# A change to a kernel

A Trainium2 kernel in Tile. Each change is traced through the code before it is run; then its result is given, and at the end why.

## The inputs

From the reference program:

~~~python
D_MODEL = 1024
BATCH = 1
SEQ = 512
DEPTH = 1
N_HEADS_A = 8
HEAD_DIM_A = 64
N_IDX_HEADS = 16
IDX_DIM = 64
TOPK_MAX = 256
N_HEADS_B = 8
QK_NOPE_DIM = 64
QK_ROPE_DIM = 32
V_DIM_B = 64
Q_LORA = 384
KV_LORA = 256
D_MIX = N_HEADS_A * HEAD_DIM_A + N_HEADS_B * V_DIM_B
D_FF = 2816
ROPE_THETA = 10000.0
EPS = 1e-6
Q_BLOCK = 128
PROJ_SIZES = (
    N_HEADS_A * HEAD_DIM_A,
    HEAD_DIM_A,
    HEAD_DIM_A,
    N_IDX_HEADS * IDX_DIM,
    IDX_DIM,
    N_IDX_HEADS,
    Q_LORA,
    KV_LORA,
    QK_ROPE_DIM,
)
D_PROJ = sum(PROJ_SIZES)
CTX_LEN = 256
GRID_W = 64
D_CONV = 1024
CONV_W = 3
N_Q_HEADS = 8
N_KV_HEADS = 2
HEAD_DIM = 128
GROUP = N_Q_HEADS // N_KV_HEADS
N_MOD = 9
Q_W = N_Q_HEADS * HEAD_DIM
KV_W = N_KV_HEADS * HEAD_DIM
PIECE_WIDTHS = (D_CONV, D_CONV, D_CONV, Q_W, KV_W, KV_W, 2 * D_MODEL)
D_IN = int(sum(PIECE_WIDTHS))
SPLITS = tuple(int(s) for s in np.cumsum(PIECE_WIDTHS)[:-1])
_drawn_inputs = setup_inputs
def setup_inputs(seed=0):
    out = dict(first_inputs(seed))
    for name, value in second_inputs(seed + 1).items():
        if name != "x":
            out[name + "_2"] = value
    return out
def setup_inputs(seed=0):
    import zlib
    import numpy as np
    out = dict(_drawn_inputs(seed))
    spreads = {}
    factors = {'g_q_lat': 5.279,
     'g_kv_lat': 3.717,
     'ctx_2': 8.0,
     'c_ctx_2': 3.475,
     'b_mod_2': 2.702,
     'norm1_g_2': 3.57,
     'norm3_g_2': 3.589,
     'q_norm_g_2': 8.0,
     'k_norm_g_2': 8.0}
    for name, (base, spread) in spreads.items():
        noise = np.random.default_rng([zlib.crc32(name.encode()), seed]).standard_normal(out[name].shape)
        drawn = base * np.exp(spread * noise) if base else spread * noise
        out[name] = __import__('jax').numpy.asarray(drawn.astype(out[name].dtype))
    for name, factor in factors.items():
        out[name] = (out[name] * factor).astype(out[name].dtype)
    return out
~~~

## The kernel

This version passes the check below. Parts that the changes do not touch are left out, as marked.

~~~python
import numpy as np
import concourse.bass as bass
import concourse.bacc as bacc
import concourse.tile as tile
from concourse import mybir
from concourse.bass_utils import run_bass_kernel_spmd
F32 = mybir.dt.float32
F32R = mybir.dt.float32r
AF = mybir.ActivationFunctionType
OP = mybir.AluOpType
AX = mybir.AxisListType
PS = bass.MemoryType.PSUM
D = 1024
S = 512
C = 256
KT = 8
FF = 22
EPS = 1e-6
NEG = -1e30
LOW = -3e38
GONE = -3.4e38
THETA = 10000.0
CH = 8
PARTS1 = [11, 11]
PARTS2 = [8, 7, 7]
VEC = {}
# ... lines 27 to 33 left out
NVEC = _n
TABLES = ["ca", "sa", "ck", "sk", "cb", "sb", "cx", "sx"]
def tables():
    def ang(pos, dim_exp):
        inv = (THETA ** (-dim_exp)).astype(np.float32)
        return (pos.astype(np.float32)[None, :] * inv[:, None]).astype(np.float32)
    def cs(a):
        a = a.astype(np.float64)
        return np.cos(a).astype(np.float32), np.sin(a).astype(np.float32)
# ... lines 43 to 49 left out
    for a in (np.tile(a64, (4, 1)), k, np.tile(a32, (8, 1)), np.tile(ax, (2, 1))):
        out += list(cs(a))
    return np.ascontiguousarray(np.stack(out))
def blocks(w):
    k, f = w.shape
    return w.reshape(k // 128, 128, f // 128, 128).transpose(2, 0, 1, 3)
def pack(i):
    out = []
    n = [0]
    def add(b):
        b = b.reshape(-1, 128, 128)
        out.append(b)
        n[0] += len(b)
    def align(m):
        r = -n[0] % m
        if r:
            add(np.zeros((r, 128, 128), np.float32))
    def cols(w, idx):
        idx = np.asarray(idx)
        g = w[:, np.maximum(idx, 0)]
        if (idx < 0).any():
            g = np.where(idx >= 0, g, np.float32(0))
        return g
    def ffn(gate, up, down, parts, twice=False):
        g, u, d = blocks(gate), blocks(up), blocks(down)
        f0 = 0
        for n, p in enumerate(parts):
            f = f0
            if n == 0:
                for _ in range(2 if twice else 1):
                    add(np.stack([g[0], u[0], g[1], u[1]], 1))
                f = 2
            for f in range(f, f0 + p):
                add(g[f])
                add(u[f])
            for _ in range(2 if twice and n == len(parts) - 1 else 1):
                for m in range(KT):
                    add(d[m, f0:f0 + p])
            f0 += p
        align(CH)
    R = lambda a, m: list(range(a, a + m))
    ffn(i["w1_gate"][0], i["w1_up"][0], i["w1_down"][0], PARTS1)
    w = i["w_in"][0]
    qa, ka, va, qi, ki, wi, cq, ckv, kr = [int(v) for v in np.cumsum([0, 512, 64, 64, 1024, 64, 16, 384, 256])]
    for e in range(2):
        add(blocks(cols(w, R(ki + 32 * e, 32) + R(ka + 32 * e, 32) + R(kr + 16 * e, 16)
                        + ([-1] * 16 if e else R(wi, 16)) + R(va + 32 * e, 32))))
    def pairs(base, m):
        for p in range(m):
            for e in range(2):
                add(blocks(cols(w, sum([R(base + 64 * (4 * p + h) + 32 * e, 32) for h in range(4)], []))))
    pairs(qi, 4)
    add(blocks(w[:, cq:cq + 384]))
    add(blocks(w[:, ckv:ckv + 256]))
    wi_ = i["w_in"][0]
    def qaproj(p, e):
        add(blocks(cols(wi_, sum([R(qa + 64 * (4 * p + h) + 32 * e, 32) for h in range(4)], []))))
# ... lines 107 to 110 left out
    qaproj(0, 1)
    wkv = i["w_ukv"][0]
    d = blocks(i["w_out"][0])
    def mla(p):
        add(blocks(cols(w, R(96 * 2 * p, 64) + R(96 * (2 * p + 1), 64))))
        add(blocks(cols(wkv, R(128 * 2 * p, 64) + R(128 * (2 * p + 1), 64))))
        if p % 2 == 0:
            align(2)
            add(blocks(cols(wkv, sum([R(128 * (2 * p + h) + 64, 64) for h in range(4)], []))).transpose(1, 0, 2, 3))
    def wout(h, m):
        add(d[m, 4 * h:4 * h + 4])
    for t in ORDER1:
        {"mla": mla, "wout": wout, "qa": qaproj}[t[1]](*t[2:])
    align(CH)
    ffn(i["w2_gate"][0], i["w2_up"][0], i["w2_down"][0], PARTS1)
    w = i["ffn1_w_in_2"][0]
    ffn(w[:, :2816], w[:, 2816:], i["ffn1_w_out_2"][0], PARTS2, True)
    w = i["w_in_2"][0]
    q0, k0, v0, g0 = 3072, 4096, 4352, 4608
    def half(base, e):
        return sum([R(base + 128 * h + 64 * a + 32 * e, 32) for h in range(2) for a in range(2)], [])
    for _ in range(2):
        for e in range(2):
            add(blocks(cols(w, half(k0, e))))
        add(blocks(w[:, v0:v0 + 256]).transpose(1, 0, 2, 3))
    wb = blocks(w)
    for what, m, e in ORDER2:
        if what == "conv":
            add(wb[(8, 16, 0)[e] + m])
        else:
            add(blocks(cols(w, half(q0 + 256 * m, e))))
    bc, ba = blocks(i["w_branch_conv_2"][0]), blocks(i["w_branch_attn_2"][0])
    gt = g0 // 128
    for m in range(KT):
        add(wb[gt + m])
        add(bc[m])
        add(wb[gt + 8 + m])
        add(ba[m])
    add(blocks(i["w_out_2"][0]))
    w = i["ffn2_w_in_2"][0]
    ffn(w[:, :2816], w[:, 2816:], i["ffn2_w_out_2"][0], PARTS1)
    align(CH)
    a = np.concatenate(out)
    return np.ascontiguousarray(a.reshape(-1, CH, 128, 128).transpose(0, 2, 1, 3)).reshape(-1, 128, CH * 128)
ORDER1 = [(-1, "mla", 0), (-1, "qa", 1, 0), (-1, "qa", 1, 1), (0, "mla", 1), (1, "mla", 2), (2, "mla", 3)]
ORDER1 += [(10 + _m, "wout", 1, _m) for _m in range(8)] + [(99, "wout", 0, _m) for _m in range(8)]
ORDER2 = [("q", _p, _e) for _p in range(4) for _e in range(2)] + [("conv", _m, _e) for _m in range(8) for _e in range(3)]
def host(i):
    f = lambda a: np.asarray(a)
    i = {k: f(v) for k, v in i.items()}
    col = lambda a: a.reshape(-1, 128).T
    vec = np.zeros((128, NVEC), np.float32)
    def put(name, a):
        a = np.asarray(a)
        vec[:, VEC[name]:VEC[name] + a.shape[1]] = a
    for name, key in (("g_ffn1", "g_ffn1"), ("g_mix", "g_mix"), ("g_ffn2", "g_ffn2"), ("norm1", "norm1_g_2"),
                      ("norm2", "norm2_g_2"), ("norm3", "norm3_g_2"), ("b_mod", "b_mod_2"),
                      ("q_lat", "g_q_lat"), ("kv_lat", "g_kv_lat")):
        put(name, col(i[key][0]))
    put("g_final", col(i["g_final"]))
    put("final", col(i["final_g_2"]))
    for j in range(3):
        put(f"conv{j}", col(i["conv_w_2"][0, j]))
    for n in "qk":
        g = i[f"{n}_norm_g_2"][0].reshape(2, 2, 32)
        for e, c in ((0, "A"), (1, "B")):
            put(n + c, np.tile(g[:, e].reshape(64), 2)[:, None])
    return {
        "xT": np.ascontiguousarray(i["x"][0].T).reshape(KT, 128, S),
        "ctxT": np.ascontiguousarray(i["ctx_2"][0].T.reshape(4, 2, 128, C).transpose(0, 2, 1, 3)).reshape(4, 128, 2 * C),
        "W": pack(i),
        "wmod": np.ascontiguousarray(i["w_mod_2"][0].T.reshape(72, 128, 2, 512).transpose(0, 2, 1, 3)),
        "cc": np.ascontiguousarray(np.broadcast_to(
            np.stack([i["c_2"][0], i["c_ctx_2"]]).reshape(2, 2, 1, 512), (2, 2, 128, 512))),
        "vec": vec,
        "tab": tables(),
    }
def build(nc, tc, a, o, stop=None):
    from contextlib import ExitStack
    with ExitStack() as es:
        pool = lambda name, bufs, **kw: es.enter_context(tc.tile_pool(name=name, bufs=bufs, **kw))
        P = dict(c=pool("consts", 1), sm=pool("small", 6), w=pool("weights", 3), a=pool("attn", 24),
                 s=pool("slots", 58), p=pool("psum", 8, space=PS),
                 d=pool("dram", 8, space=bass.MemoryType.DRAM))
        with tc.manual_schedule(engines={mybir.EngineType.PE, mybir.EngineType.SP}):
            body(nc, tc, a, o, P, stop)
def body(nc, tc, a, o, P, stop):
    V, A, G, T, Y = nc.vector, nc.scalar, nc.gpsimd, nc.tensor, nc.sync
    cp = P["c"]
    def f32(t):
        return t.bitcast(F32)
    def slot(name, dt=F32):
        return P["s"].tile([128, 512], dt, name=name, tag="s")
    def aslot(name, dt=F32):
        return P["a"].tile([128, 512], dt, name=name, tag="a")
    def psum(name):
        return P["p"].tile([128, 512], F32, name=name, tag="p")
    def small(name, w=1):
        return P["sm"].tile([128, w], F32, name=name)
    st = {"n": 0, "lo": V}
    nch = a["W"].shape[0]
    def dma(dst, src):
        Y.dma_start(dst, src)
    raw, conv_ = {}, {}
    def parts(c):
        n = 2 if c == 0 else 1
        return [slice(i * CH * 128 // n, (i + 1) * CH * 128 // n) for i in range(n)]
    def wload(c):
        if c < nch:
            raw[c] = P["w"].tile([128, CH * 128], F32, name="wraw")
            for r in parts(c):
                dma(raw[c][:, r], a["W"][c][:, r])
    def wsplit(c):
        if c < nch:
            w = raw.pop(c)
            hi = P["w"].tile([128, CH * 128], F32R, name="whi")
            lo = P["w"].tile([128, CH * 128], F32R, name="wlo")
            for r in parts(c):
                A.activation(hi[:, r], w[:, r], AF.Copy)
                st["lo"].tensor_tensor(lo[:, r], w[:, r], f32(hi[:, r]), op=OP.subtract)
            conv_[c] = hi, lo
    def take(n):
        got = []
        for _ in range(n):
            b = st["n"]
            st["n"] += 1
            if b % CH == 0:
                c = b // CH
                conv_.pop(c - 1, None)
                wload(c + 3)
                for i in {0: (0, 1), 1: (2, 3)}.get(c, (c + 2,)):
                    wsplit(i)
            j = b % CH
            got.append(tuple(t[:, 128 * j:128 * j + 128] for t in conv_[b // CH]))
        return got
    def take_wide(n):
        b = st["n"]
        assert b % n == 0 and CH % n == 0
        take(n)
        j = b % CH
        return tuple(t[:, 128 * j:128 * (j + n)] for t in conv_[b // CH])
    def align(n):
        st["n"] += -st["n"] % n
    def mm1(p, w, act, first, last):
        (wh, wl), (h, l) = w, act
        T.matmul(p, wh, h, start=first, stop=False)
        T.matmul(p, wh, l, start=False, stop=False)
        T.matmul(p, wl, h, start=False, stop=last)
    def mm(p, ws, acts):
        n = len(acts)
        for k in range(n):
            mm1(p, ws[k], acts[k], k == 0, k == n - 1)
    def split(src, alloc=slot, lo=None, n=512, name="sp"):
        h = alloc(name + "h", F32R)
        l = alloc(name + "l", F32R)
        A.activation(h[:, :n], src, AF.Copy)
        (lo or V).tensor_tensor(l[:, :n], src, f32(h[:, :n]), op=OP.subtract)
        return h, l
    vec = cp.tile([128, NVEC], F32, name="vec")
    vc = lambda name, k=0: vec[:, VEC[name] + k:VEC[name] + k + 1]
    vcs = lambda name, w=8: vec[:, VEC[name]:VEC[name] + w]
    ones = cp.tile([128, 1], F32, name="ones")
    V.memset(ones, 1.0)
    A.activation(cp.tile([128, 1], F32, name="silu_table"), ones, AF.Silu)
# ... lines 275 to 278 left out
    def x_load(k):
        if k < KT:
            x.append(slot("x"))
            dma(x[k], a["xT"][k])
    x_load(1)
    wload(1)
    ident = cp.tile([128, 128], F32, name="ident")
    V.memset(ident, 1.0)
    G.affine_select(out=ident, in_=ident, pattern=[[1, 128]], compare_op=OP.is_equal, fill=0.0, base=0,
                    channel_multiplier=-1)
    identr = cp.tile([128, 128], F32R, name="identr")
    V.tensor_copy(identr, ident)
    half2 = cp.tile([128, 2], F32, name="half2")
# ... lines 292 to 294 left out
    mhalf = cp.tile([128, 8], F32, name="mhalf")
    G.memset(mhalf, -0.5)
    cmf = cp.tile([128, 128], F32, name="cmf")
    G.memset(cmf, 0.0)
    G.affine_select(out=cmf, in_=cmf, pattern=[[-1, 128]], compare_op=OP.is_ge, fill=NEG, base=0,
                    channel_multiplier=1)
    cmask = cp.tile([128, 128], F32R, name="cmask")
    V.tensor_copy(cmask, cmf)
    def colsum(sq, n, rhs=None):
        rhs = ones if rhs is None else rhs
        w = rhs.shape[-1]
        p = psum("ss")
        for j in range(n // 128):
            T.matmul(p[:, w * j:w * j + w], sq[:, 128 * j:128 * j + 128], rhs, start=True, stop=True)
        return p[:, :w * n // 128]
    def rstd(src, inv, post=None, base=None):
        w = src.shape[-1]
        v = small("var", 8)[:, :w]
        if base is None:
            V.tensor_scalar(v, src, inv, EPS, op0=OP.mult, op1=OP.add)
        else:
            V.scalar_tensor_tensor(v, src, inv, base, op0=OP.mult, op1=OP.add)
        y = small("rstd", 8)[:, :w]
        G.tensor_tensor(y, v, mhalf[:, :w], op=OP.pow)
        if post is not None:
            V.tensor_scalar(y, y, post, None, op0=OP.mult)
        return y
    def bcast(y, n, per=1, name="rb", alloc=slot, first=None):
        p = psum("bc")
        if per > 1:
            w = y.shape[-1]
            wide = alloc("wide")
            V.tensor_copy(wide[:, :n].rearrange("p (c d) -> p c d", c=w), y.unsqueeze(2).to_broadcast([128, w, n // w]))
        for j in range(n // 128):
            l = wide[:, 128 * j:128 * j + 128] if per > 1 else y[:, j:j + 1].to_broadcast([128, 128])
            T.matmul(p[:, 128 * j:128 * j + 128], l, ident, start=True, stop=True)
        if first is not None:
            V.tensor_tensor(first, first, p[:, :n], op=OP.mult)
        rb = alloc(name)
        A.activation(rb[:, :n], p[:, :n], AF.Copy)
        return rb
    pending, fresh = [], []
    def tick():
        for g in list(pending):
            if next(g, "end") == "end":
                pending.remove(g)
        pending.extend(fresh)
        fresh.clear()
    def later(g):
        next(g)
        fresh.append(g)
    def drain(until=lambda: not pending and not fresh):
        while not until():
            tick()
    class Squares:
        def __init__(self):
            self.acc = None
        def add(self, t, scale=None, eng=None, last=False):
            s = slot("sq")[:, :t.shape[-1]]
            if scale is None:
                A.activation(s, t, AF.Square)
            else:
                A.activation(s, t, AF.Square, scale=scale)
            if last:
                self.last = s
            elif self.acc is None:
                self.acc = s
            else:
                (eng or G).tensor_tensor(self.acc, self.acc, s, op=OP.add)
        def early(self, inv=1.0, eps=0.0):
            self.base = small("base", 4)
            V.tensor_scalar(self.base, colsum(self.acc, 512), inv, eps, op0=OP.mult, op1=OP.add)
    def gsplit1(t, gain):
        h = slot("xh", F32R)
        l = slot("xl", F32R)
        A.activation(h, t, AF.Identity, scale=gain)
        V.scalar_tensor_tensor(l, t, gain, f32(h), op0=OP.mult, op1=OP.subtract)
        return h, l
    def silu_mul(pg, pu, rb, n=512):
        s = slot("silu")[:, :n]
        if rb is not None:
            g = slot("gate")[:, :n]
            V.tensor_tensor(g, pg, rb, op=OP.mult)
            A.activation(s, g, AF.Silu)
            V.tensor_tensor(g, pu, rb, op=OP.mult)
            G.tensor_tensor(s, s, g, op=OP.mult)
        else:
            A.activation(s, pg, AF.Silu)
            V.tensor_tensor(s, pu, s, op=OP.mult)
        return s
    wm = {"n": 0}
    macc = {e: cp.tile([128, 2, w], F32, name=f"macc{e}") for e, w in ((0, 72), (1, 40))}
    def mod_side(n):
        cc = {}
        def f():
            if not cc:
                for e in range(2):
                    for h in range(2):
                        cc[e, h] = slot("cc")
                        dma(cc[e, h], a["cc"][e, h])
                        A.activation(cc[e, h], cc[e, h], AF.Silu)
            for _ in range(n):
                if wm["n"] >= 144:
                    return
                c, h = divmod(wm["n"], 2)
                wm["n"] += 1
                t = slot("wmod")
                dma(t, a["wmod"][c, h])
                for e in range(2 if c < 40 else 1):
                    j = slot("junk")
                    V.scalar_tensor_tensor(j, t, 1.0, cc[e, h], op0=OP.mult, op1=OP.mult,
                                           accum_out=macc[e][:, h, c:c + 1])
        return f
    def mod_end():
        out = []
        for e, w in ((0, 72), (1, 40)):
            m = cp.tile([128, w], F32, name=f"mod{e}")
            V.tensor_tensor(m, macc[e][:, 0, :], macc[e][:, 1, :], op=OP.add)
            V.tensor_tensor(m, m, vcs("b_mod", w), op=OP.add)
            out.append(m)
        return out
    def ffn(acts, rb, parts, down, side=None, post=None):
        for n, p in enumerate(parts):
            hs = []
            def emit(pg, pu):
                hs.append(split(silu_mul(pg, pu, rb), alloc=aslot if len(hs) < 11 else slot, lo=G, name="ff"))
                if side:
                    side()
            f0 = 0
            if n == 0:
                ps = [psum("pk") for _ in range(4)]
                for k in range(KT):
                    act = acts(k) if callable(acts) else acts[k]
                    ws = take(4)
                    for q in range(4):
                        mm1(ps[q], ws[q], act, k == 0, k == KT - 1)
                    if callable(acts):
                        acts.got.append(act)
                if callable(acts):
                    acts = acts.got
                if rb is not None:
                    rb.ss()
                f0 = 2
            for f in range(f0, p):
                pg, pu = psum("pg"), psum("pu")
                mm(pg, take(8), acts)
                if n == 0 and f == f0:
                    if rb is not None:
                        rb = rb.bc()
                    emit(*ps[:2])
                mm(pu, take(8), acts)
                if n == 0 and f == f0:
                    emit(*ps[2:])
                emit(pg, pu)
            for m in range(KT):
                pd = psum("pd")
                mm(pd, take(p), hs)
                down(m, pd)
                if post and n == len(parts) - 1:
                    post(m)
                if side:
                    side()
        align(CH)
    class Lazy:
        def __init__(self, f):
            self.f, self.got = f, []
        def __call__(self, k):
            return self.f(k)
    class Rms:
        def __init__(self, sq, n=512, inv=1.0 / D, post=None, alloc=slot):
            self.sq, self.n, self.inv, self.post, self.alloc = sq, n, inv, post, alloc
        def ss(self):
            self.y = rstd(colsum(self.sq.acc, self.n), self.inv, self.post)
        def bc(self):
            return bcast(self.y, self.n, alloc=self.alloc)[:, :self.n]
    def finish(ts):
        for k in range(KT):
            dma(o[k], ts[k])
    def down_half(m, pd):
        V.scalar_tensor_tensor(x[m], pd, 0.5, x[m], op0=OP.mult, op1=OP.add)
    class Next:
        def __init__(self, gain, keep=None):
            self.gain, self.acts, self.sq, self.keep = gain, [], Squares(), keep
        def __call__(self, m):
            self.acts.append(gsplit1(x[m], vc(self.gain, m)))
            self.sq.add(x[m], eng=V if m == KT - 1 else G)
            self.rms = Rms(self.sq)
            if self.keep is not None:
                dma(self.keep[m], x[m])
    def start_k(k):
        r = gsplit1(x[k], vc("g_ffn1", k))
        x_load(k + 2)
        if k == 0:
            wload(2)
        sq0.add(x[k])
        return r
    sq0 = Squares()
    dx1 = P["d"].tile([KT, 128, 512], F32, name="dx1", tag="dx")
    nx = Next("g_mix", dx1)
    ffn(Lazy(start_k), Rms(sq0), PARTS1, down_half, mod_side(2), nx)
    if stop == 1:
        return finish(x)
    x = [None] * KT
    acts = nx.acts
    tab = {}
    def table(name):
        if name not in tab:
            t = slot("t" + name)
            dma(t, a["tab"][TABLES.index(name)])
            tab[name] = t
        return tab[name]
    def project(tiles, acts, name="pj"):
        tick()
        p = psum(name)
        mm(p, take(tiles), acts)
        return p
    def rope(pA, pB, c, s, eng=None):
        eng = eng or G
        t = [aslot("rp") for _ in range(4)]
        V.tensor_tensor(t[0], pA, c, op=OP.mult)
        V.tensor_tensor(t[1], pB, s, op=OP.mult)
        eng.tensor_tensor(t[0], t[0], t[1], op=OP.subtract)
        V.tensor_tensor(t[2], pA, s, op=OP.mult)
        V.tensor_tensor(t[3], pB, c, op=OP.mult)
        eng.tensor_tensor(t[2], t[2], t[3], op=OP.add)
        return t[0], t[2]
    def rsplit(ab, n=512, lo=G):
        return [split(t, alloc=aslot, n=n, lo=lo, name="rs") for t in ab]
    def spill(ab, n=512):
        d = P["d"].tile([4, 128, n], F32, name="spill", tag=f"d{n}")
        for r in range(2):
            for e in range(2):
                dma(d[2 * e + r], f32(ab[r][e][:, :n]))
        return d
    tabs = ckr, skr, car, sar = [table(n) for n in ("ck", "sk", "ca", "sa")]
    pk = project(8, acts), project(8, acts)
    nx.rms.ss()
    p = [project(8, acts)]
    rb = nx.rms.bc()
    for t in tabs:
        G.tensor_tensor(t, t, rb, op=OP.mult)
    st["lo"] = G
    dk = []
    def kstack(r0):
        h = slot("ksh", F32R)
        l = slot("ksl", F32R)
        for r in range(2):
            dma(f32(h[64 * r:64 * r + 64]), dk[0][0:2, r0:r0 + 32, :])
        dma(f32(l[:64]), dk[0][2:4, r0:r0 + 32, :])
        return h, l
    ki, ka = [], []
    krs = slot("krs", F32R)
    def k_side():
        r = rsplit(rope(*pk, ckr, skr, V), lo=V)
        yield
        dk.append(spill(r))
        yield
        ki.extend(kstack(0))
        ka.extend(kstack(32))
        for r, c in enumerate((0, 2, 0)):
            dma(f32(krs[32 * r:32 * r + 32]), dk[0][c:c + 2, 64:80, :])
    vah = slot("vah", F32R).rearrange("p (j e d) -> p j e d", j=4, e=2)
    val = slot("val", F32R).rearrange("p (j e d) -> p j e d", j=4, e=2)
    wi = cp.tile([128, 4, 16], F32, name="wi")
    def v_side():
        vat = [slot("vat") for _ in range(2)]
        for e in range(2):
            V.tensor_tensor(vat[e], pk[e], rb, op=OP.mult)
        yield
        va = slot("va").rearrange("p (j d) -> p j d", j=4)
# ... lines 565 to 572 left out
        for e in range(2):
            A.activation(vah[:, :, e, :], va[:, :, :64], AF.Copy)
            G.tensor_tensor(val[:, :, e, :], va[:, :, :64], f32(vah[:, :, e, :]), op=OP.subtract)
    def stacks(d, hs):
        out = []
        for h in hs:
            t = slot("qs", F32R)
            dma(f32(t), d[:, 32 * h:32 * h + 32, :])
            out.append(t)
        return out
    def stack_logits(p, q, k, j, last=True):
        n = 128 * (j + 1)
        T.matmul(p[:, :n], q[:, 128 * j:128 * j + 128], k[0][:, :n], start=True, stop=False)
        T.matmul(p[:, :n], q[:64, 128 * j:128 * j + 128], k[1][:64, :n], start=False, stop=last)
# ... lines 587 to 591 left out
        G.affine_select(out=t[:, n:n + 128], in_=t[:, n:n + 128], pattern=[[-1, 128]], compare_op=OP.is_ge,
                        fill=LOW, base=0, channel_multiplier=1)
        score[j] = t
    qst = {}
    def index(pr, hs):
        drain(lambda: pr in qst)
        for h in hs:
            for j in range(1, 4):
                n = 128 * (j + 1)
                p = psum("pi")
                stack_logits(p, qst[pr][h], ki, j)
                r = aslot("relu")
                A.activation(r[:, :n], p[:, :n], AF.Relu)
                V.scalar_tensor_tensor(score[j][:, :n], r[:, :n], wi[:, j, 4 * pr + h:4 * pr + h + 1],
                                       score[j][:, :n], op0=OP.mult, op1=OP.add)
    def q_side(key, ab, store=qst, wait=1):
        r = rsplit(ab, lo=V)
        yield
        d = spill(r)
        for _ in range(wait):
            yield
        store[key] = stacks(d, range(4))
# ... lines 614 to 626 left out
    def latent_raw(n, idx):
        raw, sq = [], Squares()
        for i in range(n):
            p = project(8, acts)
            t = slot("lat")
            V.tensor_tensor(t, p, rb, op=OP.mult)
            sq.add(t)
            raw.append(t)
            for _ in range(idx.pop(0) if idx else 0):
                index(*heads.pop(0))
        return raw, sq
    class Latent:
        def __init__(self, raw, sq, gain, inv, post=None):
            self.raw, self.gain = raw, gain
            self.rms = Rms(sq, 512, inv, post)
        def acts(self):
            r = self.rms.bc()
            out = []
            for m, t in enumerate(self.raw):
                V.scalar_tensor_tensor(t, t, vc(self.gain, m), r, op0=OP.mult, op1=OP.mult)
                out.append(split(t, lo=G, name="lt"))
            return out
    def topk():
        for r in range(16):
            for j in range(1, 4):
                n = 128 * (j + 1)
                m8 = P["sm"].tile([128, 8], F32, name="m8")
                V.max(m8, score[j][:, :n])
                V.match_replace(out=score[j][:, :n], in_to_replace=m8, in_values=score[j][:, :n],
                                imm_value=GONE)
                yield
# ... lines 658 to 662 left out
    V.tensor_tensor(raw0[1], lkv, rb, op=OP.mult)
# ... lines 664 to 666 left out
        V.tensor_scalar(t, t, 0.125, None, op0=OP.mult)
    qas, qap = {}, []
    def qa_proj(pr, e):
        qap.append(project(8, acts))
        if e:
            later(q_side(pr, rope(*qap, car, sar), qas, 5))
            qap.clear()
# ... lines 674 to 679 left out
    def pe_side():
        r = rsplit(rope(*p, tcb, tsb, V), lo=V)
        yield
        dpe.append(spill(r))
        yield
# ... lines 685 to 687 left out
    PC = (slice(0, 128), slice(0, 256), slice(128, 512), slice(0, 512))
    PT = (0, 1, 0, 2)
    def soft(qk, mask):
# ... lines 691 to 696 left out
        for js in ((0, 2), (1,), (3,)):
# ... lines 698 to 700 left out
            for j in js:
                V.tensor_reduce(nm[:, j:j + 1], ps[j], axis=AX.X, op=OP.max, negate=True)
                A.activation(Ps[j], ps[j], AF.Exp, bias=nm[:, j:j + 1], accum_out=ssum[:, j:j + 1])
        def norm():
            ri = small("ri", 4)
            V.reciprocal(ri, ssum)
            for j in range(4):
                G.tensor_scalar(Ps[j], Ps[j], ri[:, j:j + 1], 1.0, op0=OP.mult, op1=OP.mult)
# ... lines 709 to 727 left out
    def pv(tr, vpad):
        po = psum("pO")
        for kb in (0, 1, 3, 2):
            vh, vl = vpad(kb)
            q0 = 128 * kb
            h, l = tr[kb]
            T.matmul(po[:, q0:], vh, h, start=kb == 0, stop=False, skip_group_check=True)
            T.matmul(po[:, q0:], vl, h, start=False, stop=False, skip_group_check=True)
            T.matmul(po[:, q0:], vh, l, start=False, stop=kb == 2, skip_group_check=True)
        return po
    def dmask(p, j):
        T.matmul(p, identr, masks[j][:, :128 * (j + 1)] if j else cmask, start=False, stop=True)
    def mmask(p, j):
        T.matmul(p[:, 128 * j:128 * j + 128], identr, cmask, start=False, stop=True)
    outs, mouts = [], []
    def out_half(lst, e, po):
        if e == 0:
            lst.append((slot("oh", F32R), slot("ol", F32R)))
        h, l = lst[-1]
        r = slice(64 * e, 64 * e + 64)
        A.activation(h[r], po[r], AF.Copy)
        V.tensor_tensor(l[r], po[r], f32(h[r]), op=OP.subtract)
    def dsa(h):
        drain(lambda: h // 4 in qas)
        q = qas[h // 4][h % 4]
        Ps, norm = soft(lambda p, j: stack_logits(p, q, ka, j, last=False), dmask)
        def rest(tr):
            out_half(outs, h % 2, pv(tr, lambda kb: tuple(t[:, kb].rearrange("p e d -> p (e d)")
                                                          for t in (vah, val))))
        return norm, lambda: trans(Ps), rest
    mp = {}
    def mla_proj(pr):
# ... lines 760 to 763 left out
        if pr % 2 == 0:
            align(2)
            ws = [take_wide(2), take_wide(2)]
            vs = []
            for b in range(2):
                pw = psum("pv")
                for i in range(2):
                    t0, c = 256 * b + 128 * i, slice(256 * i, 256 * i + 256)
                    for k in range(2):
                        h, l = (t[:, t0:t0 + 128] for t in kvn[k])
                        wh, wl = ws[k]
                        T.matmul(pw[:, c], h, wh, start=k == 0, stop=False)
                        T.matmul(pw[:, c], l, wh, start=False, stop=False)
# ... lines 777 to 784 left out
    qpes = {}
    def qpe_load(pr):
        if pr in qpes:
            return
        qpes[pr] = []
        for e in range(2):
            t = slot("qpe", F32R)
            hh = 16 * (2 * pr + e)
            for r, c in enumerate((0, 0, 2)):
                dma(f32(t[32 * r:32 * r + 32]), dpe[0][c:c + 2, hh:hh + 16, :])
            qpes[pr].append(t)
    def mla(hd):
        (qh, ql), (kh, kl), v = mp[hd // 2]
        drain(lambda: dpe)
        qpe_load(hd // 2)
        qpe = qpes[hd // 2]
        e = hd % 2
        r = slice(64 * e, 64 * e + 64)
        def qk(p, j):
            n = 128 * (j + 1)
            c = slice(128 * j, 128 * j + 128)
            T.matmul(p, qh[r, c], kh[r, :n], start=True, stop=False)
            T.matmul(p, ql[r, c], kh[r, :n], start=False, stop=False)
            T.matmul(p, qh[r, c], kl[r, :n], start=False, stop=False)
            T.matmul(p, qpe[e][:96, c], krs[:96, :n], start=False, stop=False)
        Ps, norm = soft(qk, mmask)
        def rest(tr):
            out_half(mouts, e, pv(tr, lambda kb: v[kb]))
        return norm, lambda: trans(Ps), rest
    nx = Next("g_ffn2")
    def wout(h, m):
        if h == 1:
            x[m] = slot("x")
            dma(x[m], dx1[m])
        pd = psum("pd")
        mm(pd, take(4), (outs, mouts)[h])
        V.tensor_tensor(x[m], pd, x[m], op=OP.add)
        if h == 0:
            nx(m)
    order = list(ORDER1)
    def fill(i):
        while order and order[0][0] <= i:
            t = order.pop(0)
            {"mla": mla_proj, "wout": wout, "qa": qa_proj}[t[1]](*t[2:])
    fill(-1)
    trs, rests, prev = {}, {}, None
    for i in range(18):
        if i == 8:
            for _ in topk():
                pass
            masks = {}
            for j in range(1, 4):
                n = 128 * (j + 1)
                masks[j] = slot("mask", F32R)
                V.tensor_scalar(masks[j][:, :n], score[j][:, :n], -3.3e38, NEG, op0=OP.is_gt, op1=OP.mult)
        if i < 16:
            norm, tf, rests[i] = mla(i) if i < 8 else dsa(i - 8)
            norm()
        fill(i)
        if i > 0 and prev:
            trs[i - 1] = prev()
        prev = tf if i < 16 else None
        if i > 1:
            rests.pop(i - 2)(trs.pop(i - 2))
        if i == 5:
            st["lo"] = V
    fill(99)
    align(CH)
    if stop == 2:
        return finish(x)
    st["lo"] = V
    md = {}
    def derive():
        ml, mc = mod_end()
        def gain(name, m, i, nm, base=None):
            t = cp.tile([128, 8], F32, name=nm)
            V.scalar_tensor_tensor(t, m[:, 8 * i:8 * i + 8], 1.0, vcs(name), op0=OP.add, op1=OP.mult)
            if base:
                V.tensor_tensor(t, t, vcs(base), op=OP.mult)
            return t
        def halved(m, i, nm):
            t = cp.tile([128, 8], F32, name=nm)
            V.tensor_scalar(t, m[:, 8 * i:8 * i + 8], 0.5, None, op0=OP.mult)
            return t
        md.update(ml=ml, mc=mc, g1c=gain("norm1", mc, 1, "g1c"), g1x=gain("norm1", ml, 1, "g1x", "g_final"),
                  g2c=gain("norm2", mc, 4, "g2c"), g2x=gain("norm2", ml, 4, "g2x"),
                  g3x=gain("norm3", ml, 7, "g3x"), h2x=halved(ml, 2, "h2x"), h2c=halved(mc, 2, "h2c"),
                  h8x=halved(ml, 8, "h8x"))
    col = lambda name, k: md[name][:, k:k + 1]
    mls = lambda i: (lambda k: md["ml"][:, 8 * i + k:8 * i + k + 1])
    mcs = lambda i: (lambda k: md["mc"][:, 8 * i + k:8 * i + k + 1])
    cx = []
    cxt = lambda k: cx[k // 2][:, 256 * (k % 2):256 * (k % 2) + 256]
    def shifted(t, shift, h, l):
        A.activation(h, t, AF.Identity, bias=shift)
        V.scalar_tensor_tensor(l, t, shift, f32(h), op0=OP.add, op1=OP.subtract)
    class Ctx:
        def __init__(self, gain, shift):
            self.gain, self.shift, self.sq = gain, shift, None
        def square(self, t):
            if self.sq is None:
                self.sq = Squares()
            self.sq.add(t, eng=V)
        def squares(self):
            sq = self.sq
            s = slot("sq")[:, :256]
            V.tensor_tensor(s, sq.acc[:, :256], sq.acc[:, 256:], op=OP.add)
            sq.acc = s
            self.rms = Rms(sq, 256)
        def acts(self):
            r = self.rms.bc()
            out = []
            for k in range(KT):
                if k % 2 == 0:
                    H, L, t = slot("ch", F32R), slot("cl", F32R), slot("ct")
                c = slice(256 * (k % 2), 256 * (k % 2) + 256)
                V.scalar_tensor_tensor(t[:, c], cxt(k), col(self.gain, k), r, op0=OP.mult, op1=OP.mult)
                shifted(t[:, c], self.shift(k), H[:, c], L[:, c])
                out.append((H[:, c], L[:, c]))
            return out
    class Mod:
        def __init__(self, gain, shift, final=False):
            self.gain, self.shift, self.final = gain, shift, final
            self.xg, self.sq, self.sq1 = [], Squares(), Squares()
        def __call__(self, m):
            e = V if m > KT - 3 else G
            self.sq.add(x[m], eng=e, last=m == KT - 1)
            if self.final:
                self.sq1.add(x[m], scale=vc("g_final", m), eng=e, last=m == KT - 1)
            t = slot("xg")
            A.activation(t, x[m], AF.Identity, scale=col(self.gain, m))
            self.xg.append(t)
        def ss(self):
            self.sq.early(1.0 / D, EPS)
            if self.final:
                self.sq1.early()
            y = rstd(colsum(self.sq.last, 512), 1.0 / D, base=self.sq.base)
            if self.final:
                self.y0 = y
                t = small("t4", 4)
                s1 = small("s1", 4)
                V.tensor_tensor(s1, colsum(self.sq1.last, 512), self.sq1.base, op=OP.add)
                V.tensor_tensor(t, y, y, op=OP.mult)
                V.tensor_tensor(t, t, s1, op=OP.mult)
                y1 = rstd(t, 1.0 / D)
                y = small("y01", 4)
                V.tensor_tensor(y, self.y0, y1, op=OP.mult)
            self.y = y
        def bc(self):
            self.r = bcast(self.y, 512, first=self.xg[0])
        def act(self, k, even=()):
            t = self.xg[k]
            if k:
                (V if k in even else G).tensor_tensor(t, t, self.r, op=OP.mult)
            h, l = slot("xh", F32R), slot("xl", F32R)
            shifted(t, self.shift(k), h, l)
            return h, l
    nm = Mod("g1x", mls(0), final=True)
    def post(m):
        if m == 0:
            mod_side(200)()
            derive()
            for k in range(4):
                t = slot("cx")
                dma(t, a["ctxT"][k])
                cx.append(t)
            c1 = md["c1"] = Ctx("g1c", mcs(0))
# ... lines 952 to 966 left out
    for n, p in enumerate(PARTS2):
        hs, hc = [], []
        def emit_c(pg, pu):
            sc = silu_mul(pg, pu, None, 256)
            f = len(hc)
            if f % 2 == 0:
                emit_c.t = slot("fch", F32R), slot("fcl", F32R)
            H, L = (t[:, 256 * (f % 2):256 * (f % 2) + 256] for t in emit_c.t)
            A.activation(H, sc, AF.Copy)
            G.tensor_tensor(L, sc, f32(H), op=OP.subtract)
            hc.append((H, L))
        def emit_x(pg, pu):
            hs.append(split(silu_mul(pg, pu, None), alloc=aslot, lo=G, name="ff"))
# ... lines 980 to 1017 left out
        last = n == len(PARTS2) - 1
        def down_c(m, ws):
            pc = psum("pc")
            mm(pc[:, :256], ws, hc)
            V.scalar_tensor_tensor(cxt(m), pc[:, :256], col("h2c", m), cxt(m), op0=OP.mult, op1=OP.add)
# ... lines 1023 to 1047 left out
    def assemble(ab, e, dst, n, c0=0):
        for i in range(2):
            for r in range(2):
                dma(f32(dst[i][64 * r:64 * r + 64, c0:c0 + n]), f32(ab[r][i][64 * e:64 * e + 64, :n]))
    def headnorm(pA, pB, gA, gB, n, post, cs, done):
        s0, s1 = aslot("hs")[:, :n], aslot("hs")[:, :n]
        A.activation(s0, pA, AF.Square)
        A.activation(s1, pB, AF.Square)
        V.tensor_tensor(s0, s0, s1, op=OP.add)
# ... lines 1057 to 1061 left out
        V.scalar_tensor_tensor(tA, pA, gA, r, op0=OP.mult, op1=OP.mult)
        V.scalar_tensor_tensor(tB, pB, gB, r, op0=OP.mult, op1=OP.mult)
# ... lines 1064 to 1075 left out
    def heads_out(name, lst):
        def done(ab):
            for e in range(2):
                t = slot(name + "h", F32R), slot(name + "l", F32R)
                assemble(ab, e, t, 512)
                lst.append(t)
        return done
    kc = slot("kch", F32R), slot("kcl", F32R)
    def kc_out(ab):
        for e in range(2):
            assemble(ab, e, kc, 256, 256 * e)
    vt = {}
    def values(b, src, ws):
        p = psum("pv")
        for i in range(2):
            c = slice(256 * i, 256 * i + 256)
            j = i if b == 0 else 2 * (b - 1) + i
            for k in range(KT):
                h, l = (t[:, 128 * j:128 * j + 128] for t in src[k])
                wh, wl = ws[k]
                T.matmul(p[:, c], h, wh, start=k == 0, stop=False)
                T.matmul(p[:, c], l, wh, start=False, stop=False)
                T.matmul(p[:, c], h, wl, start=False, stop=k == KT - 1)
        vt[b] = split(p, name="vt")
# ... lines 1100 to 1106 left out
    dx = P["d"].tile([KT, 128, 512], F32, name="dx2", tag="dx")
# ... lines 1108 to 1113 left out
    ws = [take_wide(2) for k in range(KT)]
# ... lines 1115 to 1118 left out
    def vblk(kb, kv):
        c = slice(256 * (kb % 2) + 128 * kv, 256 * (kb % 2) + 128 * kv + 128)
        return tuple(t[:, c] for t in vt[kb // 2])
    oh = []
    class Head:
        def __init__(self, q, kv):
            self.q, self.kv = q, kv
            self.P0, self.P1 = [], []
            self.sums = small("sums", 8)
        def logits(self, j2):
# ... lines 1129 to 1144 left out
            for e in range(2):
# ... lines 1146 to 1151 left out
                self.P1.append(P1t[:, cb])
        def norm(self, j2):
            c = slice(2 * j2, 2 * j2 + 2)
            ri = small("ri2", 2)
            V.tensor_tensor(ri, self.sums[:, c], self.sums[:, 4 + 2 * j2:6 + 2 * j2], op=OP.add)
            V.reciprocal(ri, ri)
            for e in range(2):
                for t in (self.P1[2 * j2 + e], self.P0[2 * j2 + e]):
                    G.tensor_scalar(t, t, ri[:, e:e + 1], 1.0, op0=OP.mult, op1=OP.mult)
        def trans(self, kb):
            pt = psum("pT")
            for j in range(4):
                src = self.P1[j][:, 128 * kb:128 * kb + 128] if kb < 2 else self.P0[j][:, 128 * (kb - 2):128 * (kb - 1)]
                T.transpose(pt[:, 128 * j:128 * j + 128], src, ident)
            return split(pt, alloc=aslot, name="T")
        def pv(self, po, tr, kb):
            vh, vl = vblk(kb, self.kv)
            th, tl = tr
            T.matmul(po, vh, th, start=kb == 0, stop=False)
            T.matmul(po, vl, th, start=False, stop=False)
            T.matmul(po, vh, tl, start=False, stop=kb == 5)
    qt, qp = [], []
    def qproj(m, e):
        qp.append(project(8, xa))
        if e:
            later(headnorm(*qp, vc("qA"), vc("qB"), 512, 128.0 ** -0.5, (cX, sX), heads_out("q", qt)))
            qp.clear()
    yc, cvp = [], []
    def conv(m, part):
# ... lines 1181 to 1185 left out
        if part == 1:
            u, cg = slot("cu"), cvp[0]
            V.tensor_tensor(u, cvp[1], cg, op=OP.mult)
            V.tensor_scalar(cg, u, vc("conv1", m), None, op0=OP.mult)
            V.scalar_tensor_tensor(cg[:, 1:], u[:, :511], vc("conv0", m), cg[:, 1:], op0=OP.mult, op1=OP.add)
            V.scalar_tensor_tensor(cg[:, :511], u[:, 1:], vc("conv2", m), cg[:, :511], op0=OP.mult, op1=OP.add)
        if part == 2:
            y = cvp[0]
            V.tensor_tensor(y, cvp[2], y, op=OP.mult)
            yc.append(split(y, alloc=slot if m < 6 else aslot, lo=G, name="yc"))
            cvp.clear()
    order = list(ORDER2)
    def nxt():
        if order:
            t = order.pop(0)
            (conv if t[0] == "conv" else qproj)(*t[1:])
    for _ in range(11):
        nxt()
    prev = None
    for h in range(9):
        drain(lambda: len(qt) > min(h, 7))
        cur = Head(qt[h], h // 4) if h < 8 else None
        tr = {}
        if prev:
            po = psum("pO")
            tr[0], tr[1] = prev.trans(0), prev.trans(1)
        if cur:
            cur.logits(0)
        nxt()
        if prev:
            prev.pv(po, tr[0], 0)
            prev.pv(po, tr[1], 1)
            tr[2], tr[3] = prev.trans(2), prev.trans(3)
        if cur:
            cur.norm(0)
            cur.logits(1)
        else:
            nxt()
        if prev:
            prev.pv(po, tr[2], 2)
            prev.pv(po, tr[3], 3)
            tr[4], tr[5] = prev.trans(4), prev.trans(5)
        if cur:
            cur.norm(1)
        nxt()
        if prev:
            prev.pv(po, tr[4], 4)
            prev.pv(po, tr[5], 5)
            oh.append(split(po, name="o"))
        prev = cur
    while order:
        nxt()
    merged = []
    for m in range(KT):
        g = []
        for src in (yc, oh):
            pg = project(8, xa)
            s = aslot("sig")
            A.activation(s, pg, AF.Sigmoid)
            pb = project(8, src)
            V.tensor_tensor(s, pb, s, op=OP.mult)
            g.append(s)
        G.tensor_tensor(g[0], g[0], g[1], op=OP.add)
        merged.append(split(g[0], lo=G, name="mg"))
    nm3 = Mod("g3x", mls(6))
    x = [slot("x") for _ in range(KT)]
    for k in range(KT):
        dma(x[k], dx[k])
    for m in range(KT):
        pd = project(8, merged)
        V.scalar_tensor_tensor(x[m], pd, mls(5)(m), x[m], op0=OP.mult, op1=OP.add)
        nm3(m)
    if stop == 5:
        return finish(x)
    def down8(m, pd):
        V.scalar_tensor_tensor(x[m], pd, col("h8x", m), x[m], op0=OP.mult, op1=OP.add)
    fin = {}
    def post8(m):
        if not fin:
            fin["sq"], fin["x"] = Squares(), []
        fin["sq"].add(x[m], eng=V if m > KT - 3 else G, last=m == KT - 1)
        t = slot("xf")
        A.activation(t, x[m], AF.Identity, scale=vc("final", m))
        fin["x"].append(t)
    nm3.ss()
    nm3.bc()
    ffn(Lazy(nm3.act), None, PARTS1, down8, None, post8)
    fin["sq"].early(1.0 / D, EPS)
    r = bcast(rstd(colsum(fin["sq"].last, 512), 1.0 / D, base=fin["sq"].base), 512)
    for k in range(KT):
        t = fin["x"][k]
        (G if k % 3 == 2 else V).tensor_tensor(t, t, r, op=OP.mult)
        dma(o[k], t)
    assert st["n"] == a["W"].shape[0] * CH, (st["n"], a["W"].shape)
def kernel(**inputs):
    nc = bacc.Bacc("TRN2", target_bir_lowering=False, num_devices=1)
    arrays = {"in_" + k: v for k, v in host(inputs).items()}
    a = {k[3:]: nc.dram_tensor(k, v.shape, mybir.dt.from_np(v.dtype), kind="ExternalInput").ap()
         for k, v in arrays.items()}
    o = nc.dram_tensor("out", (KT, 128, S), F32, kind="ExternalOutput").ap()
    with tile.TileContext(nc, schedule_with_timeline_sim=True) as tc:
        build(nc, tc, a, o)
    r = run_bass_kernel_spmd(nc, [arrays], core_ids=[0])
    y = np.asarray(r.results[0]["out"]).reshape(D, S)
    return np.ascontiguousarray(y.T)[None]
~~~

## The check

Each version is built for the chip and then run in the instruction-level simulator with its race detector on. The run must end, and the outputs must be finite and agree with the reference within bounds. A version can fail by a data race, a semaphore race, a deadlock, NaN or inf, wrong values, a read of memory that it has not written, or a refusal by the build. The simulator fills memory that was never written with NaN and refuses most reads of bytes that still belong to an earlier tile. Tile gives a tile its slot at its first write; tiles of one tag take their slots in the order in which the code first writes them, while other ready work may be reordered; a deadlock over slots is found when the kernel is built. The race detector takes semaphore waits and drains, with what follows from them, as order. Queue order serves between TensorE's matmuls and transposes, except in the row-tile case below; on another engine it does not order a compute instruction's write after an earlier compute instruction's read, whatever the distance. It also counts as data races, when nothing orders them, two engines on one PSUM bank and 32-partition quadrant, reads included; two matmuls from different row tiles of one tiling mode into one bank and quadrant; and two Pool instructions in which different Q7 cores both read or both write the same 16 partitions, the cores being counted from each operand's start partition. A wait on an engine's compute instruction covers its earlier compute instructions. Most reads of SBUF or PSUM bytes last written under another tensor's name are refused, padding included.

## Change 1, to the kernel above

~~~diff
--- before.py
+++ after.py
@@ -827,7 +827,7 @@
             t = order.pop(0)
             {"mla": mla_proj, "wout": wout, "qa": qa_proj}[t[1]](*t[2:])
     fill(-1)
-    trs, rests, prev = {}, {}, None
+    tfs, trs, rests = {}, {}, {}
     for i in range(18):
         if i == 8:
             for _ in topk():
@@ -838,14 +838,14 @@
                 masks[j] = slot("mask", F32R)
                 V.tensor_scalar(masks[j][:, :n], score[j][:, :n], -3.3e38, NEG, op0=OP.is_gt, op1=OP.mult)
         if i < 16:
-            norm, tf, rests[i] = mla(i) if i < 8 else dsa(i - 8)
+            norm, tfs[i], rests[i] = mla(i) if i < 8 else dsa(i - 8)
             norm()
         fill(i)
-        if i > 0 and prev:
-            trs[i - 1] = prev()
-        prev = tf if i < 16 else None
-        if i > 1:
-            rests.pop(i - 2)(trs.pop(i - 2))
+        for q in (i - 2,) if i < 12 else (i - 2, i - 1) if i == 12 else (i - 1,):
+            if q in tfs:
+                trs[q] = tfs.pop(q)()
+            if q - 1 in trs:
+                rests.pop(q - 1)(trs.pop(q - 1))
         if i == 5:
             st["lo"] = V
     fill(99)
~~~

### Trace

1. The diff, hunk by hunk.
- Hunk 1: `prev` gives way to the dict `tfs`. No tile is touched.
- Hunk 2: `tf` is stored as `tfs[i]`. The calls of `trans` and `rest` move into a loop over `q`. This alters the issue order on TensorE, the lifetime of `Ps` and of the tiles that `trans` returns, the reads of `mp`, `vah` and `val`, the time at which `outs` and `mouts` fill, and the pressure on tags "a" (24 slots), "s" (58) and "p" (8). No instruction, operand or shape is added.

2. Old schedule. On trip i: softmax(i), `fill(i)`, trans(i-1), rest(i-2). So trans(15) runs at i=16 and rest(15) at i=17.

3. New schedule by hand.
- i=0: q=-2, nothing. i=1: q=-1, nothing.
- i=2: q=0, trans(0); -1 is not in `trs`.
- i=3: q=1, trans(1), rest(0).
- i=9: q=7, trans(7), rest(6).
- i=10: q=8, trans(8), rest(7).
- i=11: q=9, trans(9), rest(8).
- i=12: the expression parses as `(i-2,) if i<12 else ((i-2,i-1) if i==12 else (i-1,))`, giving q=10 then 11: trans(10), rest(9), trans(11), rest(10).
- i=13: q=12, trans(12), rest(11). `tfs[12]` was stored at i=12.
- i=15: q=14, trans(14), rest(13).
- i=16: q=15, trans(15), rest(14).
- i=17: q=16 is not in `tfs`; 15 is in `trs`, so rest(15).

Each head 0..15 gets one trans and one rest, in ascending order. No key is popped twice or missed.

4. Does `out_half` keep its pairing? `if e == 0: lst.append(...)` and `h, l = lst[-1]` need the even head before the odd one. The ascending order of step 3 gives that for `mouts` (heads 0..7) and `outs` (8..15). Partitions 0..63 come from the even head and 64..127 from the odd one, so both halves are written.

5. Do the closures still hold the right objects one trip later? `lambda: trans(Ps)` binds the `Ps` of its own `mla` or `dsa` call. `rest` binds `v`, `e` and `h` locally. `vah` and `val` are not rebound in the printed lines. `masks` is read only in `dmask`, inside `soft`, whose timing is unchanged. The delay alters no binding.

6. Is `mouts` complete when `wout(1, m)` first reads it? ORDER1 holds `(10 + _m, "wout", 1, _m)`, so the first call is `fill(10)`, and `fill(i)` stands before the `q` loop. In the old schedule rest(7) ran at i=9, one trip before `fill(10)`. In the new one rest(7) runs at i=10, after `fill(10)`.

7. State of `mouts` at `fill(10)`. Rests 0..6 have run. rest(6) has e=0, so it appended the fourth pair `(slot("oh", F32R), slot("ol", F32R))`. `len(mouts)` is 4, matching `take(4)`, so `mm` raises no index error and the weight stream stays aligned. rest(6) wrote only `h[r]` and `l[r]` with `r = slice(0, 64)`. Partitions 64..127 of that pair are written by rest(7), which has not been traced yet.

8. The read. `mm(pd, take(4), (outs, mouts)[h])` at k=3 runs `mm1` with `act = mouts[3]`: `T.matmul(p, wh, h, ...)`, `T.matmul(p, wh, l, ...)`, `T.matmul(p, wl, h, ...)`. The moving operand is the whole [128, 512] tile, so all 128 partitions are read. The Trainium skill, "SBUF — State Buffer", states that an operand's partitions come from dim 0 of its access pattern, here 128 rows. The tiles own their slots from the first write in rest(6), so allocation succeeds.

9. Could scheduling put rest(7) ahead of this read? Dependencies follow the traced order. The matmuls of `wout(1, 0)` are traced before `A.activation(h[r], po[r], AF.Copy)` of rest(7), so Tile records a write after a read, and the write waits for the matmuls. On every schedule the read comes first. No race results, since the two accesses are ordered, but in the wrong direction for the data.

10. What do those bytes hold? Tag "s" has 58 slots. The first FFN, the projections and eight MLA heads have allocated many more `slot` tiles than that, most of them written over all 128 partitions and 512 columns (`x`, `xh`, `xl`, `silu`, `gate`, `wmod`, `junk`). Partitions 64..127 of the slots under `oh` and `ol` were therefore last written under an earlier tile's name. The simulator refuses such a read at the first matmul with k=3 of `wout(1, 0)`.

11. The other `wout` calls. `wout(1, 1)` runs at `fill(11)`, after rest(7) at i=10, and finds `mouts` whole. `wout(0, m)` runs in `fill(99)` after the loop, when rest(15) has completed `outs`. Only m=0 of h=1 is hit.

12. Can the build deadlock over slots first? In the old schedule, at the end of `fill(i)` the live sets were `Ps` of i and i-1 and the transposes of i-2. In the new one, for i<12, they are `Ps` of i, i-1 and i-2 and the transposes of i-3: one more set of `Ps`. `PC` and `PT = (0, 1, 0, 2)` point to three tiles a head. While trans(q) is traced, the transposes of q-1 are also live, as before. The allocation lines of `Ps` in `soft` and the body of `trans` are left out, so the tag and the total against 24 or 58 cannot be formed. The `rope` and `rsplit` tiles of `qa_proj` add to tag "a" around the early trips. A deadlock is possible but does not follow from the printed lines.

13. Tag "s" and PSUM. The `v` tiles of `mp` live one trip longer, while `oh`/`ol` are allocated one trip later. At i=8 `score` and `masks` are timed as before. In tag "p", `po = psum("pO")` is written in `pv` and drained in `out_half` within the same rest call. At i=12 two trans and two rest calls run in sequence, each releasing its banks. The printed lines add no long-lived bank.

14. `tick()` timing. `tick` is called from `project` and `drain`; their order in the loop is untouched, so `qas` and `dpe` arrive as before.

15. Weighing. The fault certain on every schedule is the read of `mouts[3]` partitions 64..127 by `wout(1, 0)` at `fill(10)`, before rest(7) writes them. A slot deadlock at build would be met earlier, but it is only possible and rests on lines left out. That those slot bytes had never been written is unlikely by step 10. The forecast is that the build completes and the simulator refuses that matmul's read of bytes belonging to an earlier tile.

Verdict before the run: it reads memory that it has not written, or goes out of bounds (chance of passing: 3 in 100).

### Result

The version read memory that it had not written, or went out of bounds.

~~~text
RuntimeError: Attempt to read data for sbuf tensor oh_5398 (id: 1051) accessed memory that's potentially conflicting with
  - sq_3682 (line 203, 
~~~

## Trying a fix

Steps 6 to 10 of the trace found this fault. The refused read is of `oh_5398`, the high tile of `mouts[3]`, and the bytes still belong to `sq_3682`, a tile of `Squares.add` on tag "s". The message is cut after `(line 203, `. The repair must put rest(7) before `wout(1, 0)`.

~~~diff
--- before.py
+++ after.py
@@ -154,5 +154,5 @@
     return np.ascontiguousarray(a.reshape(-1, CH, 128, 128).transpose(0, 2, 1, 3)).reshape(-1, 128, CH * 128)
 ORDER1 = [(-1, "mla", 0), (-1, "qa", 1, 0), (-1, "qa", 1, 1), (0, "mla", 1), (1, "mla", 2), (2, "mla", 3)]
-ORDER1 += [(10 + _m, "wout", 1, _m) for _m in range(8)] + [(99, "wout", 0, _m) for _m in range(8)]
+ORDER1 += [(11 + _m, "wout", 1, _m) for _m in range(8)] + [(99, "wout", 0, _m) for _m in range(8)]
 ORDER2 = [("q", _p, _e) for _p in range(4) for _e in range(2)] + [("conv", _m, _e) for _m in range(8) for _e in range(3)]
 def host(i):
~~~

`wout(1, 0)` now runs at `fill(11)`, after rest(7) at i=10. The delay of trans and rest stays. The list keeps its order, so `pack` and `take` still agree. `wout(1, 7)`, numbered 18, falls to `fill(99)`, ahead of every `wout(0, m)`, so `x[7]` exists in time. Each `x` slot is taken one trip later, while all of `mouts` lives past the loop. The failing build completed, so a new slot deadlock is a small risk. Chance of passing: 90 in 100.

The patched version passed the check.

The run confirms the patch: `wout(1, 0)` now reads `mouts[3]` after rest(7), and the build finds no slot deadlock; no chip ran the patched version. It cures the fault and keeps the whole delay. Trip 10 gives up its `wout` as filler work, and `wout(1, 7)` moves behind the loop, so `mouts` stays live longer. Catching up in the `q` loop at trip 9 instead of 12 would also put rest(7) before `fill(10)`, with less of the delay kept.

## Why change 1 failed

The rule comes from the code and the check: Tile orders conflicting accesses as traced, and most reads of bytes last written under another tensor's name, this matmul's among them, are refused. In the original kernel, rest(7) at trip 9, one trip before `fill(10)`, protected these lines.

By the code, a chip would be harmed too (not run): stale bytes would replace head 7's output in the sum added to `x[0]`.

The trace in hindsight. Steps 6 to 10 decided it, and they hold.

Step 13 is false in part: "`oh`/`ol` are allocated one trip later" holds for five of eight pairs (heads 0, 2, 4, 6, 8). Rests 10, 12 and 14 run at trips 12, 14 and 16, as before.

Step 12 rested on left-out lines of `soft` and `trans` and said so. The failing version and the patched version were both built without a slot deadlock, which settles that doubt. The pass of the patched version shows no second fault behind the first.

To carry over. When a change delays a stage of a software pipeline by a trip, recompute the trip of its last write and compare it with the fixed trip keys of its readers and their place in the loop body. A tile filled in two halves passes a length check after the first half, so check each half.
